# Gate matrix split in two: scatter-add through DRAM for the first 128 tokens, one-hot matmuls for the other 128, with the SBUF layout, schedule and loads that go with it

A Trainium2 kernel in raw Bass, reviewed for correctness before it was run.

## The reference

~~~python
import math
import jax, jax.numpy as jnp
from jax import lax
import numpy as np
D_MODEL = 1024
BATCH = 1
SEQ = 256
DEPTH = 1
GRID_W = 64
N_DIFF_HEADS = 4
DIFF_HEAD_DIM = 64
DIFF_V_DIM = 2 * DIFF_HEAD_DIM
ROPE_THETA = 500000.0
ROPE_DIM = DIFF_HEAD_DIM // 4
Q_BLOCK = 128
N_NA_HEADS = 8
NA_HEAD_DIM = 64
NA_KR_MAX = 8
NA_KC = 16
A_QK_W = N_DIFF_HEADS * 2 * DIFF_HEAD_DIM
A_V_W = N_DIFF_HEADS * DIFF_V_DIM
B_W = N_NA_HEADS * NA_HEAD_DIM
IN_W = 2 * A_QK_W + A_V_W + 3 * B_W + 2 * D_MODEL
PEER_HEADS = 8
PEER_N_KEYS = 128
PEER_N_EXPERTS = PEER_N_KEYS * PEER_N_KEYS
PEER_QUERY_DIM = 256
PEER_TOPK = 16
PEER_TOKEN_BLOCK = 128
EPS = 1e-6
kernel_name = "hybrid_diffattn_natten_peer_block"
def rmsnorm(x, g):
    xf = x.astype(jnp.float32)
    y = xf * lax.rsqrt(jnp.mean(xf * xf, axis=-1, keepdims=True) + EPS)
    return (y * g.astype(jnp.float32)).astype(x.dtype)
def rope_tables(seq_len):
    inv_freq = ROPE_THETA ** (-jnp.arange(0, ROPE_DIM, 2, dtype=jnp.float32) / ROPE_DIM)
    ang = jnp.arange(seq_len, dtype=jnp.float32)[:, None] * inv_freq[None, :]
    return jnp.cos(ang), jnp.sin(ang)
def apply_partial_rope(x, cos, sin):
    xr, xp = x[..., :ROPE_DIM], x[..., ROPE_DIM:]
    half = ROPE_DIM // 2
    x1, x2 = xr[..., :half], xr[..., half:]
    c, s = cos.astype(x.dtype), sin.astype(x.dtype)
    rot = jnp.concatenate([x1 * c - x2 * s, x2 * c + x1 * s], axis=-1)
    return jnp.concatenate([rot, xp], axis=-1)
def differential_attention(q, k, v, lam, lam_init, subln_g):
    B, S, _ = v.shape
    H, d = N_DIFF_HEADS, DIFF_HEAD_DIM
    q = q.reshape(B, S, H, 2, d).transpose(0, 2, 3, 1, 4)
    k = k.reshape(B, S, H, 2, d).transpose(0, 2, 3, 1, 4)
    v = v.reshape(B, S, H, DIFF_V_DIM).transpose(0, 2, 1, 3)
    cos, sin = rope_tables(S)
    q = apply_partial_rope(q, cos, sin) * (d ** -0.5)
    k = apply_partial_rope(k, cos, sin)
    n_blocks = S // Q_BLOCK
    qb = q.reshape(B, H, 2, n_blocks, Q_BLOCK, d).transpose(3, 0, 1, 2, 4, 5)
    lam_v = lam.astype(v.dtype)
    def block(q_blk):
        s = jnp.einsum('bhmqd,bhmkd->bhmqk', q_blk, k).astype(jnp.float32)
        p = jax.nn.softmax(s, axis=-1).astype(v.dtype)
        a = p[:, :, 0] - lam_v * p[:, :, 1]
        return jnp.einsum('bhqk,bhkv->bhqv', a, v)
    o = lax.map(block, qb)
    o = o.transpose(1, 0, 3, 2, 4).reshape(B, S, H, DIFF_V_DIM)
    o = rmsnorm(o, subln_g) * (1.0 - lam_init)
    return o.reshape(B, S, H * DIFF_V_DIM)
def neighbourhood_attention(q, k, v, rpb):
    B, S, _ = q.shape
    H, d = N_NA_HEADS, NA_HEAD_DIM
    rows = S // GRID_W
    kr = min(NA_KR_MAX, rows)
    def to_grid(t):
        return t.reshape(B, rows, GRID_W, H, d).transpose(0, 3, 1, 2, 4)
    qg = to_grid(q) * (d ** -0.5)
    kg, vg = to_grid(k), to_grid(v)
    cols = jnp.arange(GRID_W)
    col_start = jnp.clip(cols - NA_KC // 2, 0, GRID_W - NA_KC)
    col_idx = col_start[:, None] + jnp.arange(NA_KC)[None, :]
    col_bias_idx = col_idx - cols[:, None] + (NA_KC - 1)
    def row_block(r):
        rs = jnp.clip(r - kr // 2, 0, rows - kr)
        k_rows = lax.dynamic_slice_in_dim(kg, rs, kr, axis=2)
        v_rows = lax.dynamic_slice_in_dim(vg, rs, kr, axis=2)
        k_nb = k_rows[:, :, :, col_idx, :]
        v_nb = v_rows[:, :, :, col_idx, :]
        q_r = lax.dynamic_index_in_dim(qg, r, axis=2, keepdims=False)
        row_bias_idx = rs + jnp.arange(kr) - r + (NA_KR_MAX - 1)
        bias = rpb[:, row_bias_idx[:, None, None], col_bias_idx[None, :, :]]
        bias = bias.transpose(0, 2, 1, 3)
        s = jnp.einsum('bhcd,bhicjd->bhcij', q_r, k_nb) + bias[None]
        s = s.astype(jnp.float32).reshape(B, H, GRID_W, kr * NA_KC)
        p = jax.nn.softmax(s, axis=-1).astype(v.dtype).reshape(B, H, GRID_W, kr, NA_KC)
        return jnp.einsum('bhcij,bhicjd->bhcd', p, v_nb)
    o = lax.map(row_block, jnp.arange(rows))
    return o.transpose(1, 0, 3, 2, 4).reshape(B, S, H * d)
def peer_ffn(x, w_query, sub_keys, expert_u, expert_v):
    B, S, D = x.shape
    TB, PH, K = PEER_TOKEN_BLOCK, PEER_HEADS, PEER_TOPK
    xt = x.reshape(B * S // TB, TB, D)
    def block(xb):
        q = (xb @ w_query).reshape(TB, PH, 2, PEER_QUERY_DIM // 2)
        s = jnp.einsum('thpd,hpkd->thpk', q, sub_keys).astype(jnp.float32)
        v_half, i_half = lax.top_k(s, K)
        cand = v_half[:, :, 0, :, None] + v_half[:, :, 1, None, :]
        cidx = i_half[:, :, 0, :, None] * PEER_N_KEYS + i_half[:, :, 1, None, :]
        top_s, pos = lax.top_k(cand.reshape(TB, PH, K * K), K)
        idx = jnp.take_along_axis(cidx.reshape(TB, PH, K * K), pos, axis=-1)
        g = jax.nn.softmax(top_s, axis=-1).astype(xb.dtype)
        u = expert_u[idx]
        a = jax.nn.gelu(jnp.einsum('td,thkd->thk', xb, u), approximate=False)
        return jnp.einsum('thk,thkd->td', g * a, expert_v[idx])
    return lax.map(block, xt).reshape(B, S, D)
def setup_inputs(seed: int = 0) -> dict:
    key = jax.random.key(seed)
    ks = jax.random.split(key, 20)
    f32 = jnp.float32
    nrm = lambda k, shape, scale: jax.random.normal(k, shape, f32) * scale
    return {
        "x": nrm(ks[0], (BATCH, SEQ, D_MODEL), 1.0),
        "w_in": nrm(ks[1], (DEPTH, D_MODEL, IN_W), D_MODEL ** -0.5),
        "w_proj_a": nrm(ks[2], (DEPTH, A_V_W, D_MODEL), A_V_W ** -0.5),
        "w_proj_b": nrm(ks[3], (DEPTH, B_W, D_MODEL), B_W ** -0.5),
        "w_out": nrm(ks[4], (DEPTH, D_MODEL, D_MODEL), D_MODEL ** -0.5),
        "norm_mix": 1.0 + nrm(ks[5], (DEPTH, D_MODEL), 0.02),
        "norm_ffn": 1.0 + nrm(ks[6], (DEPTH, D_MODEL), 0.02),
        "norm_final": 1.0 + nrm(ks[7], (D_MODEL,), 0.02),
        "lambda_q1": nrm(ks[8], (DEPTH, DIFF_HEAD_DIM), 0.1),
        "lambda_k1": nrm(ks[9], (DEPTH, DIFF_HEAD_DIM), 0.1),
        "lambda_q2": nrm(ks[10], (DEPTH, DIFF_HEAD_DIM), 0.1),
        "lambda_k2": nrm(ks[11], (DEPTH, DIFF_HEAD_DIM), 0.1),
        "diff_subln": 1.0 + nrm(ks[12], (DEPTH, DIFF_V_DIM), 0.02),
        "na_rpb": nrm(ks[13], (DEPTH, N_NA_HEADS, 2 * NA_KR_MAX - 1, 2 * NA_KC - 1), 0.1),
        "peer_w_query": nrm(ks[14], (DEPTH, D_MODEL, PEER_HEADS * PEER_QUERY_DIM), D_MODEL ** -0.5),
        "peer_sub_keys": nrm(ks[15], (DEPTH, PEER_HEADS, 2, PEER_N_KEYS, PEER_QUERY_DIM // 2), (PEER_QUERY_DIM // 2) ** -0.5),
        "peer_u": nrm(ks[16], (DEPTH, PEER_N_EXPERTS, D_MODEL), D_MODEL ** -0.5),
        "peer_v": nrm(ks[17], (DEPTH, PEER_N_EXPERTS, D_MODEL), 0.5),
    }
def reference(x, w_in, w_proj_a, w_proj_b, w_out, norm_mix, norm_ffn, norm_final,
              lambda_q1, lambda_k1, lambda_q2, lambda_k2, diff_subln, na_rpb,
              peer_w_query, peer_sub_keys, peer_u, peer_v):
    split_points = list(np.cumsum([A_QK_W, A_QK_W, A_V_W, B_W, B_W, B_W, D_MODEL])[:])
    h = x
    for l in range(DEPTH):
        lam_init = 0.8 - 0.6 * math.exp(-0.3 * l)
        lam = (jnp.exp(jnp.sum(lambda_q1[l].astype(jnp.float32) * lambda_k1[l].astype(jnp.float32)))
               - jnp.exp(jnp.sum(lambda_q2[l].astype(jnp.float32) * lambda_k2[l].astype(jnp.float32)))
               + lam_init)
        n = rmsnorm(h, norm_mix[l])
        proj = n @ w_in[l]
        qa, ka, va, qb, kb, vb, ga, gb = jnp.split(proj, split_points, axis=-1)
        y_a = differential_attention(qa, ka, va, lam, lam_init, diff_subln[l])
        y_b = neighbourhood_attention(qb, kb, vb, na_rpb[l])
        merged = (jax.nn.sigmoid(ga) * (y_a @ w_proj_a[l])
                  + jax.nn.sigmoid(gb) * (y_b @ w_proj_b[l]))
        h = h + merged @ w_out[l]
        h = h + peer_ffn(rmsnorm(h, norm_ffn[l]), peer_w_query[l], peer_sub_keys[l],
                         peer_u[l], peer_v[l])
    return rmsnorm(h, norm_final)
_drawn_inputs = setup_inputs
def setup_inputs(seed=0):
    import zlib
    import numpy as np
    out = dict(_drawn_inputs(seed))
    spreads = {}
    factors = {'norm_final': 2.866, 'lambda_k1': 4.413, 'lambda_q2': 4.713}
    for name, (base, spread) in spreads.items():
        noise = np.random.default_rng([zlib.crc32(name.encode()), seed]).standard_normal(out[name].shape)
        drawn = base * np.exp(spread * noise) if base else spread * noise
        out[name] = __import__('jax').numpy.asarray(drawn.astype(out[name].dtype))
    for name, factor in factors.items():
        out[name] = (out[name] * factor).astype(out[name].dtype)
    return out
~~~

## The kernel before

This version passed the check below.

Parts that the change does not touch are left out, as marked.

~~~python
from contextlib import ExitStack
import numpy as np
import concourse.bass as bass
from concourse import mybir
F32 = mybir.dt.float32
F32R = mybir.dt.float32r
U32 = mybir.dt.uint32
ALU = mybir.AluOpType
ACT = mybir.ActivationFunctionType
AX_X = mybir.AxisListType.X
P = 128
T = 256
TB = T // P
D = 1024
C = D // P
DH = 64
HA = 4
HB = 8
GRID_W, KC, KR_MAX = 64, 16, 8
ROWS = T // GRID_W
PH, NK, TOPK = 8, 128, 16
HP = PH * 2
EPS = 1e-6
LAM_INIT = 0.8 - 0.6 * float(np.exp(-0.0))
SCALE = DH ** -0.5
SINK = -3.0e38
MASKED = -1.0e30
T_QA, T_KA, T_VA = 0, HA, 2 * HA
T_QB = 3 * HA
T_KB, T_VB = T_QB + 4, T_QB + 8
T_GATE = T_QB + 12
T_PROJ = T_GATE + 16
T_OUT = T_PROJ + C
T_QUERY = T_OUT + C
T_U = T_QUERY + HP
NE_TILES = NK
T_V = T_U + NE_TILES
T_END = T_V + NE_TILES
RAW = 4
RING = 4
STORE_LAG = 5
LEAD = 3
UNROLL = 8
PIECES = ((0, 0, 512), (0, 512, 1024), (1, 0, 512), (1, 512, 768), (1, 768, 1024))
BY_DVE = 768
BY_BLOCK = 3
UNITS_A, UNITS_B = 8, 8
SLOT_A, SLOT_B = T_QB, T_GATE + 1
DVE_FRONT = (1, T_QUERY + 1)
ROPE_AT = {5: (0, 0), 6: (0, 1), 9: (1, 0), 10: (1, 1)}
BIAS_PARTS = 8
HALF_ROT = DH // 8
ROTATED = [(d + HALF_ROT) % (2 * HALF_ROT) if d < 2 * HALF_ROT else d for d in range(32)]
WARM = 12
N_COL = 2 * C + 1
WHOLE_LAG = 2
HALF = C // 2
RCOL_AT = 6
Y_AT = {T_GATE + 1: 0, T_GATE + 2: 1}
GTOK = 4
GSUB = 2
G_STEPS = T // GTOK
G_FIRST = 39
G_LAST = G_FIRST + (G_STEPS - 1) // 3 * 4 + (G_STEPS - 1) % 3
HOTS = 3
DVE_LO = 18
EXP_AT = 20
TURN_AT = 37
LO_LEAD = 2
SCAN_LAG = 6
TINY = 1.0e-30
SHORT_X, SHORT_Y = 4, 4
N_CAND = SHORT_X * TOPK + (TOPK - SHORT_X) * SHORT_Y
def g_step_at(i):
    at = i - G_FIRST
    if at < 0 or at % 4 == 3:
        return None
    k = at // 4 * 3 + at % 4
    return k if k < G_STEPS else None
CONST = {}
_at = 0
for _name, _n in (("ident", P), ("cos", T), ("sin", T), ("iota16", 16), ("mask", GRID_W)):
    CONST[_name] = (_at, _at + _n)
    _at += _n
N_CONST = _at
def unit_slot(n):
    return SLOT_A + n if n < UNITS_A else SLOT_B + n - UNITS_A
def units_at(slot, lag):
    return [n for n in range(UNITS_A + UNITS_B) if unit_slot(n) + lag == slot]
def token_pair(t):
    return T_VA <= t < T_QB or T_VB <= t < T_GATE
def bank_of(t):
    return (t // 2) % 2 if token_pair(t) else t % 2
def last_use(t):
    return max((x for x in range(t) if bank_of(x) == bank_of(t)), default=None)
def evac_engine(t):
    dve = lambda x: T_QB <= x < T_VB or T_GATE <= x < T_QUERY
    same = [x for x in range(t + 1) if dve(x) == dve(t)]
    return dve(t), len(same)
def act_takings(t):
    return sum(not evac_engine(x)[0] for x in range(t))
def build(nc, stream, vrows, const, keys, bias, lamv, gfin, h1_dram, a_dram, out):
    with ExitStack() as top:
        def psum(name, shape):
            return top.enter_context(nc.psum_tensor(name, shape, F32))
        def sem(name):
            return top.enter_context(nc.semaphore(name))
        def sbs(stack, name, shape, dt=F32):
            return stack.enter_context(nc.sbuf_tensor(name, shape, dt))
        raw = [sbs(top, f"raw{s}", [P, C, P]) for s in range(RAW)]
        whis = sbs(top, "whis", [P, RING, C, P], F32R)
# ... lines 112 to 114 left out
        with ExitStack() as front:
# ... lines 116 to 145 left out
            with ExitStack() as router:
# ... lines 147 to 152 left out
                top_i = sbs(router, "top_i", [P, TB, HP, TOPK], U32)
                top_f = sbs(router, "top_f", [P, TB, HP, TOPK])
                cand = sbs(router, "cand", [P, TB, PH, N_CAND])
                candm = sbs(router, "candm", [P, TB, N_CAND])
                pick_v = sbs(router, "pick_v", [P, TB, PH, TOPK])
                pick_p = sbs(router, "pick_p", [P, 3, TB, PH, TOPK], U32)
                pick_f = sbs(router, "pick_f", [P, 3, TB, PH, TOPK])
                pick_x = sbs(router, "pick_x", [P, 2, TB, PH, TOPK])
                h1tok = sbs(router, "h1tok", [P, TB, D])
                gdiv = sbs(router, "gdiv", [P, T])
                eq = sbs(router, "eq", [P, PH * TOPK, TOPK])
                route = sbs(router, "route", [P, TB, 3, PH, TOPK])
                gsum = sbs(router, "gsum", [P, 2, TB, PH])
        G = sbs(top, "G", [P, T, NK])
        fin = sbs(top, "fin", [P, 12])
        iota = sbs(top, "iota", [P, P])[:]
        with ExitStack() as uphase:
            xhi = sbs(uphase, "xhi", [P, C, T], F32R)
            xlo = sbs(uphase, "xlo", [P, C, T], F32R)
            routeT = sbs(uphase, "routeT", [P, 3, T])
            ghiT = sbs(uphase, "ghiT", [P, T], F32R)
            hot1 = sbs(uphase, "hot1", [P, HOTS, GSUB, P], F32R)
            ghot = sbs(uphase, "ghot", [P, HOTS, GSUB, 2, P], F32R)
            ast = [sbs(uphase, f"ast{s}", [P, T]) for s in range(2)]
        with ExitStack() as vphase:
            htok = sbs(vphase, "htok", [P, TB, D])
            gf = sbs(vphase, "gf", [P, D])
            ghi_more = [sbs(vphase, f"ghi{s}", [P, T], F32R) for s in range(2, RING)]
            glo_more = [sbs(vphase, f"glo{s}", [P, T], F32R) for s in range(2, RING)]
            glo = [sbs(vphase, f"glo{s}", [P, T], F32R) for s in range(2)] + glo_more
            vpad = sbs(vphase, "vpad", [P, 2, T])
            aring = [sbs(vphase, f"aring{s}", [P, T]) for s in range(4)]
            wfull = [sbs(vphase, f"wfull{s}", [P, T]) for s in range(2)]
            ghi = [sbs(vphase, f"ghi{s}", [P, T], F32R) for s in range(2)] + ghi_more
        rows = [raw[s][:].rearrange("p c n -> p (c n)") for s in range(TB)]
        def K(name):
            a, b = CONST[name]
            return cst[:, a:b]
        ident = K("ident")
        pO = [psum("pO0", [P, 512]), psum("pO1", [P, 512])]
        pSS = psum("pSS", [P, 2, 512])
        pS = [pSS[:, 0, :], pSS[:, 1, :]]
        pTT = psum("pTT", [P, 2, 512])
        pT = [pTT[:, 0, :], pTT[:, 1, :]]
# ... lines 197 to 261 left out
        key_scores = sem("key_scores")
        sbank_taken = sem("sbank_taken")
        pick_max = sem("pick_max")
        pick_exp = sem("pick_exp")
        routed = sem("routed")
        route_turned = sem("route_turned")
        gbanks_free = sem("gbanks_free")
        hots_ready = sem("hots_ready")
        low_hots_ready = sem("low_hots_ready")
        g_done = sem("g_done")
        g_copied = sem("g_copied")
        a_stored = [sem(f"a_stored{s}") for s in range(2)]
        a_landed = [sem(f"a_landed{s}") for s in range(4)]
        final_landed = sem("final_landed")
        w_ready = sem("w_ready")
        ghi_ready = sem("ghi_ready")
        glo_ready = sem("glo_ready")
        acc_done = sem("acc_done")
        h2_ready = sem("h2_ready")
# ... lines 281 to 290 left out
        def _(sp):
            def load_x(q):
                at = slice(N_COL + 2 * q * T if q else 0, N_COL + (2 * q + 2) * T)
                sp.dma_start(xcol[:, at], const["xcol"][:, at]).then_inc(x_landed[q], 16)
            sp.dma_start(raw[0][:, 0:HALF, :], stream[0, :, 0:HALF, :]).then_inc(head_landed, 16)
            sp.dma_start(raw[0][:, HALF:C, :], stream[0, :, HALF:C, :]).then_inc(raw_landed[0], 16)
            load_x(2)
            load_x(3)
            for t in range(1, 3):
                sp.dma_start(raw[t][:], stream[t]).then_inc(raw_landed[t], 16)
            sp.dma_start(cst[:], const["cst"]).then_inc(const_landed, 16)
            sp.dma_start(raw[3][:], stream[3]).then_inc(raw_landed[3], 16)
            sp.dma_start(rtmp[:, :, 0:2 * DH], lamv.to_broadcast([P, 2, 2 * DH])).then_inc(const_landed, 16)
            sp.dma_start(iota, const["count"]).then_inc(const_landed, 16)
            def load(t, s, row):
                sp.wait_ge(lo_ready, t - RAW + 1)
                sp.dma_start(raw[s][:], row).then_inc(raw_landed[s], 16)
            for t in range(RAW, 4 * RAW):
                load(t, t % RAW, stream[t])
                if t >= 2 * RAW:
                    part = t - 2 * RAW
                    at = (slice(None), part // 4, slice(part % 4 * 2, part % 4 * 2 + 2))
                    sp.dma_start(biasm[at], bias[at]).then_inc(bias_landed, 16)
            with sp.Fori(4, T_QUERY // RAW + 1) as g:
                for s in range(RAW):
                    load(g * RAW + s, s, stream[bass.ds(g * RAW + s, 1)])
            sp.wait_ge(tile_done, T_OUT)
            sp.dma_start(keysT[:], keys).then_inc(keys_landed, 16)
            with sp.Fori(T_QUERY // RAW + 1, T_U // RAW) as g:
                for s in range(RAW):
                    load(g * RAW + s, s, stream[bass.ds(g * RAW + s, 1)])
            sp.wait_ge(h1_taken, 4)
            sp.dma_start(h1_dram, h1tok[:]).then_inc(h1_stored, 16)
            def store(i, s2):
                sp.wait_ge(evac_act, i + (act_takings(T_U) + 1))
                sp.dma_start(a_dram[i] if isinstance(i, int) else a_dram[bass.ds(i, 1)], ast[s2][:]).then_inc(a_stored[s2], 16)
            for t in range(T_U, T_V):
                load(t, t % RAW, stream[t])
                if t >= T_U + STORE_LAG:
                    store(t - T_U - STORE_LAG, (t - T_U - STORE_LAG) % 2)
            for s in range(RAW):
                load(T_V + s, s, vrows[s:s + 1])
                i = NE_TILES + s - STORE_LAG
                store(i, i % 2)
                if i == G_LAST:
                    sp.wait_ge(g_done, 2 * G_STEPS)
                    for q in range(4):
                        sp.wait_ge(a_stored[q % 2], 16 * (q // 2 + 1))
                        sp.dma_start(aring[q][:], a_dram[q]).then_inc(a_landed[q], 16)
            def load_v(i, s):
                row = vrows[i] if isinstance(i, int) else vrows[bass.ds(i, 1)]
                sp.wait_ge(lo_ready, i + (T_V - RAW + 1))
                sp.dma_start(raw[s][:], row).then_inc(raw_landed[s], 16)
            def load_a(i, s):
                sp.wait_ge(w_ready, i - 3)
                sp.dma_start(aring[s][:], a_dram[bass.ds(i, 1)] if not isinstance(i, int) else a_dram[i]).then_inc(a_landed[s], 16)
            for s in range(RAW):
                load_v(RAW + s, s)
                i = NE_TILES + RAW + s - STORE_LAG
                if i < NE_TILES:
                    store(i, i % 2)
                sp.wait_ge(a_stored[s % 2], 16 * ((RAW + s) // 2 + 1))
                load_a(RAW + s, s)
            for s in range(2):
                sp.wait_ge(a_stored[s], 16 * (NE_TILES // 2))
            sp.wait_ge(tile_done, T_V)
            sp.wait_ge(h1_stored, 16)
            sp.dma_start(gf[:], gfin.to_broadcast([P, D])).then_inc(final_landed, 16)
            sp.dma_start(htok[:], h1_dram).then_inc(final_landed, 16)
            with sp.Fori(2, NE_TILES // RAW) as g:
                for s in range(RAW):
                    load_v(g * RAW + s, s)
                    load_a(g * RAW + s, s)
            for j, (b, lo, hi) in enumerate(((0, 0, 512), (1, 0, BY_DVE // 2), (1, BY_DVE // 2, BY_DVE))):
                sp.wait_ge(out_ready, min(j + 1, 2))
                sp.dma_start(out[:, b, lo:hi], rows[b][:, lo:hi]).then_inc(out_stored, 16)
            sp.wait_ge(out_stored, 16 * 5)
        @block.gpsimd
        def _(pool):
            pool.memset(ones[:], 1.0).then_inc(ones_ready, 1)
            def low(t, s):
                pool.wait_ge(hi_ready, t)
                pool.tensor_tensor(wlo[s], raw[s][:], whi[s].bitcast(F32), ALU.subtract).then_inc(lo_ready, 1)
            pool.wait_ge(lo_ready, T_QUERY + 1)
            for t in range(T_QUERY + 1, T_U + DVE_LO):
                low(t, t % RING)
        @block.scalar
        def _(act):
            def hi(t, s, turn):
                act.wait_ge(raw_landed[s], turn * 16)
                if not (isinstance(t, int) and t < RING):
                    act.wait_ge(tile_done, t - RING + 1)
                act.activation(whi[s], raw[s][:], ACT.Copy).then_inc(hi_ready, 1)
            def landings(t):
                return t // RAW + 1
            def hi_at(t):
# ... lines 387 to 399 left out
            for q in range(2):
                at = slice(N_COL + 2 * q * T if q else 0, N_COL + (2 * q + 2) * T)
                act.dma_start(xcol[:, at], const["xcol"][:, at]).then_inc(x_landed[q], 16)
            act.preload_act_table(ACT.Sqrt)
            for c in range(C):
# ... lines 405 to 409 left out
            for half in range(2):
                part = slice(half * HALF, (half + 1) * HALF)
                act.wait_ge(raw_landed[1], 16)
                act.activation(whi[1][:, part], raw[1][:, part], ACT.Copy).then_inc(hi_ready if half else second_hi, 1)
            hi_at(2)
            raw_copy(0)
            act.activation(gates[:, 0:C // 2, :], xT[:, 0:C // 2, :], ACT.Square).then_inc(squares, 1)
            hi_at(3)
            for k in range(T_PROJ):
# ... lines 419 to 438 left out
                for n in units_at(k - 1, 3):
                    if n < UNITS_A:
                        act.wait_ge(pv_done, n + 1)
                        act.activation(gates[:, n // 2, n % 2 * P:(n % 2 + 1) * P], pM[n % 2][:, 0:P], ACT.Square, accum_out=ssA[:, 1, n:n + 1])
                        act.activation(oA[:, n // HA, n % HA, :], pM[n % 2][:, 0:P], ACT.Copy).then_inc(pv_taken, 1)
                    else:
                        act.wait_ge(pv_done, n + 1)
                        act.activation(yhi[:, HA + (n - UNITS_A) % HA, (n - UNITS_A) // HA * P:((n - UNITS_A) // HA + 1) * P], pM[n % 2][:, 0:P], ACT.Copy).then_inc(yb_hi, 1)
                for n in units_at(k, 1):
                    if n >= UNITS_A:
# ... lines 449 to 515 left out
            def u_tile(i):
# ... lines 517 to 523 left out
                if i == EXP_AT:
                    act.wait_ge(pick_max, 1)
                    act.activation(route[:, :, 2, :, :], route[:, :, 2, :, :], ACT.Exp).then_inc(pick_exp, 1)
                    act.preload_act_table(ACT.Gelu)
                k = g_step_at(i)
# ... lines 529 to 534 left out
            def w_hi(i, s):
                act.wait_ge(w_ready, i + 1)
                if not (isinstance(i, int) and i < 2):
                    act.wait_ge(tile_done, i + (T_V - RING + 1))
                act.activation(ghi[s % RING][:], wfull[s % 2][:], ACT.Copy).then_inc(ghi_ready, 1)
            for i in range(NE_TILES):
                u_tile(i)
# ... lines 542 to 572 left out
            act.wait_ge(fin_ms, 2)
            act.activation(fin[:, 9:10], fin[:, 4:5], ACT.Sqrt, scale=1.0 / D, bias=fin[:, 8:9]).then_inc(fin_root, 1)
            rows_scaled(1, BY_DVE, fin[:, 10:11])
        @block.vector
        def _(dve):
            order = [0]
            def mark(ins):
                order[0] += 1
                ins.then_inc(dve_order, 1)
# ... lines 582 to 648 left out
            def y_parts(j, t):
# ... lines 650 to 656 left out
                at = (slice(None), slice(0, HA), slice(j * P, (j + 1) * P))
                dve.tensor_tensor(ylo[at], yf[:], yhi[at].bitcast(F32), ALU.subtract).then_inc(y_lo, 1)
            bview = biasm[:].rearrange("p b h (r c) -> p b (h r) c", c=GRID_W)
            tables = mfull
            def rope(half, part):
                raws = qkT[:, half * HA:(half + 1) * HA, :]
                turned = oB[:].rearrange("p b h v -> p (b h v)")
# ... lines 664 to 671 left out
                else:
                    link(dve.tensor_tensor(raws, raws, tables[:, 0, :].unsqueeze(1).to_broadcast([P, HA, T]), ALU.mult))
                    dve.tensor_tensor(raws, raws, turned3, ALU.add).then_inc(roped, 1)
                    dve.wait_ge(roped, half + 1)
            for k in range(T_PROJ + 1):
# ... lines 677 to 691 left out
                if T_QB <= k < T_VB or T_GATE <= k < T_PROJ:
                    dve.wait_ge(tile_done, k + 1)
                    taken = qkT[:, k - T_QB + 8, :] if k < T_VB else gates[:, k - T_GATE, :]
                    dve.tensor_tensor(taken, pO[k % 2][:, 0:T], rstd[:], ALU.mult).then_inc(evac_dve, 1)
                for n in units_at(k - 1, 3):
                    if n >= UNITS_A:
                        pair_low(n)
                for n in units_at(k, 1):
                    dve.wait_ge(exp_done, 2 * (n + 1))
                    if n < UNITS_A:
# ... lines 702 to 705 left out
                        dve.scalar_tensor_tensor(dif[:, n % 2, :], prob[:, n % 2, 0, :], rz[:, n, 0:1], rtmp[:, 0, :],
                                                 ALU.mult, ALU.add).then_inc(dif_ready, 1)
                        dve.wait_ge(dif_ready, n + 1)
                    else:
                        dve.reciprocal(rz[:, n, :], zs[:, n, :]).then_inc(inverse_ready, 1)
                for n in units_at(k, 0):
# ... lines 712 to 714 left out
                    else:
# ... lines 716 to 720 left out
                        dve.scalar_tensor_tensor(prob[:, n % 2, :, :], pSS[:, :, 0:T], SCALE,
                                                 biasm[:, b, 2 * h:2 * h + 2, :], ALU.mult, ALU.add).then_inc(scores_taken, 1)
                        dve.wait_ge(scores_taken, n - UNITS_A + 1)
                        dve.tensor_reduce(nmx[:, n, :], prob[:, n % 2, :, :], AX_X, ALU.max, negate=True).then_inc(max_ready, 1)
# ... lines 725 to 728 left out
                if T_VB <= k < T_GATE:
                    dve.wait_ge(bias_landed, 16 * BIAS_PARTS)
                    for part in (2 * (k - T_VB), 2 * (k - T_VB) + 1):
                        view = bview[:, part // ROWS, (part % ROWS) * HB:(part % ROWS + 1) * HB, :]
                        dve.tensor_tensor(view, view, K("mask").unsqueeze(1).to_broadcast([P, HB, GRID_W]), ALU.add).then_inc(bias_masked, 1)
                if k == T_GATE - 1:
                    dve.wait_ge(pv_taken, UNITS_A)
                    flat = oA[:].rearrange("p b h v -> p (b h) v")
                    dve.tensor_scalar(ssA[:, 0, :], ssA[:, 1, :], 1.0 / P, EPS, ALU.mult, ALU.add).then_inc(ya_meansq, 1)
                    dve.wait_ge(ya_root, 1)
                    link(dve.reciprocal(ssA[:, 1, :], ssA[:, 0, :]))
                    dve.tensor_tensor(flat, flat, ssA[:, 1, :].unsqueeze(2).to_broadcast([P, TB * HA, P]), ALU.mult).then_inc(y_ready, 1)
                if k in Y_AT:
                    y_parts(Y_AT[k], k + LEAD)
            for k in range(T_PROJ, T_OUT):
# ... lines 744 to 746 left out
                link(dve.scalar_tensor_tensor(mtmp[:, 0, :], gates[:, j, :], 1.0, pO[k % 2][:, 0:T], ALU.add, ALU.mult))
                dve.scalar_tensor_tensor(mtmp[:, 1, :], gates[:, C + j, :], 1.0, pO[k % 2][:, T:2 * T], ALU.add, ALU.mult).then_inc(evac_dve, 1)
                dve.wait_ge(evac_dve, evac_engine(k)[1])
                dve.tensor_tensor(mfull[:, j % 2, :], mtmp[:, 0, :], mtmp[:, 1, :], ALU.add).then_inc(m_full, 1)
                if k < T_OUT - 1:
                    low_front(k + LEAD)
# ... lines 753 to 765 left out
            for k in range(T_OUT, T_QUERY):
                j = k - T_OUT
                dve.wait_ge(tile_done, k + 1)
                dve.scalar_tensor_tensor(xT[:, j, :], pO[k % 2][:, 0:T], 0.5, xT[:, j, :], ALU.mult, ALU.add).then_inc(evac_dve, 1)
                dve.wait_ge(evac_dve, evac_engine(k)[1])
                low_front(k + LEAD)
# ... lines 772 to 774 left out
            def top16_both(vals, idx, src, work):
                first = [mark(dve.max(vals[b][:, 0:8], src[b])) for b in range(TB)]
                left = []
                for b in range(TB):
                    dve.wait_ge(dve_order, first[b])
                    dve.max_index(idx[b][:, 0:8], vals[b][:, 0:8], src[b])
                    left.append(mark(dve.match_replace(work[b], vals[b][:, 0:8], src[b], SINK)))
                second = []
                for b in range(TB):
                    dve.wait_ge(dve_order, left[b])
                    second.append(mark(dve.max(vals[b][:, 8:16], work[b])))
                done = None
                for b in range(TB):
                    dve.wait_ge(dve_order, second[b])
                    done = mark(dve.max_index(idx[b][:, 8:16], vals[b][:, 8:16], work[b]))
                return done
# ... lines 791 to 794 left out
            for k in range(T_QUERY, T_U):
# ... lines 796 to 806 left out
                if j == 2:
                    dve.wait_ge(rstd_turned, 2)
                    dve.tensor_copy(rcol[:], pM[1][:, 0:TB * P].rearrange("p (b n) -> p b n", b=TB)[:, :, 0:1].rearrange("p b o -> p (b o)")).then_inc(rcol_ready, 1)
                if j >= SCAN_LAG:
                    best_keys(j - SCAN_LAG)
            for hp in range(HP - SCAN_LAG, HP):
                found = best_keys(hp)
            dve.wait_ge(dve_order, found)
            pairs = top_v[:].rearrange("p b (h q) k -> p b h q k", q=2)
            for b in range(TB):
# ... lines 817 to 821 left out
                found = mark(dve.tensor_tensor(cand[:, b, :, split:N_CAND].rearrange("p h (x y) -> p h x y", y=SHORT_Y),
                                               first[:, :, SHORT_X:TOPK].unsqueeze(3).to_broadcast([P, PH, TOPK - SHORT_X, SHORT_Y]),
                                               second[:, :, 0:SHORT_Y].unsqueeze(2).to_broadcast([P, PH, TOPK - SHORT_X, SHORT_Y]), ALU.add))
            dve.wait_ge(dve_order, found)
            for h in range(PH):
                found = top16_both([pick_v[:, b, h, :] for b in range(TB)], [pick_p[:, 0, b, h, :] for b in range(TB)],
                                   [cand[:, b, h, :] for b in range(TB)], [candm[:, b, :] for b in range(TB)])
            dve.wait_ge(dve_order, found)
            dve.tensor_tensor(route[:, :, 2], pick_v[:], pick_v[:, :, :, 0:1].to_broadcast([P, TB, PH, TOPK]), ALU.subtract).then_inc(pick_max, 1)
            dve.tensor_copy(top_f[:], top_i[:])
            dve.tensor_scalar(pick_p[:, 1], pick_p[:, 0], 4, None, ALU.logical_shift_right)
# ... lines 833 to 836 left out
            low_w(at_lo)
            dve.wait_ge(dve_order, found)
            link(dve.scalar_tensor_tensor(pick_x[:, 0], pick_f[:, 2], float(SHORT_X - split // SHORT_Y), pick_f[:, 1], ALU.add, ALU.max))
            link(dve.tensor_scalar(pick_f[:, 1], pick_x[:, 0], float(SHORT_Y), float(split - SHORT_X * SHORT_Y), ALU.mult, ALU.add))
# ... lines 841 to 844 left out
            for b in range(TB):
                for q in range(2):
                    found = mark(dve.tensor_tensor(eq[:], pick_x[:, q, b].rearrange("p h k -> p (h k)").unsqueeze(2).to_broadcast([P, PH * TOPK, TOPK]),
                                                   K("iota16").unsqueeze(1).to_broadcast([P, PH * TOPK, TOPK]), ALU.is_equal))
                    low_w(at_lo + 1)
                    dve.wait_ge(dve_order, found)
                    found = mark(dve.tensor_tensor(e4, e4, keys_of[:, b, :, q, :].unsqueeze(2).to_broadcast([P, PH, TOPK, TOPK]), ALU.mult))
                    low_w(at_lo + 2)
                    low_w(at_lo + 3)
                    dve.wait_ge(dve_order, found)
                    found = mark(dve.tensor_reduce(route[:, b, q].rearrange("p h k -> p (h k)"), eq[:], AX_X, ALU.add))
                    low_w(at_lo + 4)
                    low_w(at_lo + 5)
                    dve.wait_ge(dve_order, found)
                    at_lo += 5
            dve.wait_ge(pick_exp, 1)
            link(dve.tensor_reduce(gsum[:, 0], route[:, :, 2], AX_X, ALU.add))
            link(dve.reciprocal(gsum[:, 1], gsum[:, 0]))
            dve.tensor_tensor(route[:, :, 2], route[:, :, 2], gsum[:, 1].unsqueeze(3).to_broadcast([P, TB, PH, TOPK]), ALU.mult).then_inc(routed, 1)
            low_w(at_lo + 1)
            for b in range(TB):
                dve.wait_ge(route_turned, b + 1)
                found = mark(dve.tensor_copy(routeT[:, :, b * P:(b + 1) * P], pM[b][:, 0:3 * P].rearrange("p (a t) -> p a t", a=3)))
            dve.wait_ge(dve_order, found)
            whole, ratio = routeT[:, 2, :], gdiv[:]
            dve.tensor_copy(ghiT[:], whole).then_inc(gbanks_free, 1)
            dve.wait_ge(gbanks_free, 1)
            link(dve.tensor_scalar(ratio, ghiT[:].bitcast(F32), TINY, None, ALU.max))
            link(dve.reciprocal(ratio, ratio))
            link(dve.tensor_tensor(whole, whole, ghiT[:].bitcast(F32), ALU.subtract))
            dve.tensor_tensor(whole, whole, ratio, ALU.mult).then_inc(gbanks_free, 1)
            dve.wait_ge(gbanks_free, 2)
            def one_hots(u):
# ... lines 878 to 883 left out
                for tok in range(GSUB):
                    at = slice(u * GSUB + tok, u * GSUB + tok + 1)
                    last = dve.tensor_scalar(ghot[:, u % HOTS, tok, 0, :], iota, routeT[:, 0, at], ghiT[:, at].bitcast(F32), ALU.is_equal, ALU.mult)
                last.then_inc(hots_ready, 1)
            def add_low(k):
                dve.wait_ge(g_copied, k + 1)
                at = G[:, k * GTOK:(k + 1) * GTOK, :]
                dve.tensor_tensor(at, pG[k % 2][:].rearrange("p b (t h i) -> p (b t) h i", t=GSUB, h=2)[:, :, 1], at, ALU.add).then_inc(gbanks_free, 1)
            def weights(i, s, turn):
                dve.wait_ge(a_landed[s], turn * 16)
                mine = G[:, :, i:i + 1] if isinstance(i, int) else G[:, :, bass.ds(i, 1)]
                dve.tensor_tensor(wfull[s % 2][:], aring[s][:], mine.rearrange("p t o -> p (t o)"), ALU.mult).then_inc(w_ready, 1)
            def low(i, s):
                dve.wait_ge(w_ready, i + 1)
                dve.wait_ge(ghi_ready, i + 1)
                dve.tensor_tensor(glo[s % RING][:], wfull[s % 2][:], ghi[s % RING][:].bitcast(F32), ALU.subtract).then_inc(glo_ready, 1)
            def v_low(i, s):
                dve.wait_ge(hi_ready, i + T_V)
                dve.tensor_tensor(wlo[s], raw[s][:], whi[s].bitcast(F32), ALU.subtract).then_inc(lo_ready, 1)
            def next_parts(i, s, turn):
                dve.wait_ge(glo_ready, i + 1)
                if not isinstance(i, int) or i + 2 < NE_TILES:
                    weights(i + 2, (s + 2) % 4, turn)
                low(i + 1, s + 1)
                if not isinstance(i, int) or i + LEAD < NE_TILES:
                    v_low(i + LEAD, (s + LEAD) % RING)
            at_lo += 2
            one_hots(0)
            one_hots(1)
            low_w(at_lo)
            for i in range(G_FIRST, NE_TILES):
                before, ahead = g_step_at(i - 1), g_step_at(i + 1)
                if ahead is not None:
                    one_hots(2 * ahead)
                if before is not None:
                    add_low(before)
                low_w(T_U + i + LO_LEAD)
                if ahead is not None:
                    one_hots(2 * ahead + 1)
                if i == G_LAST + 1:
                    dve.wait_ge(gbanks_free, 2 + G_STEPS)
                    dve.wait_ge(g_done, 2 * G_STEPS)
                if i == NE_TILES - 3:
                    weights(0, 0, 1)
# ... lines 928 to 937 left out
            def residual(j):
                b, lo, hi = PIECES[j]
                dve.wait_ge(acc_done, j + 1)
                dve.tensor_tensor(htok[:, b, lo:hi], ends[j], htok[:, b, lo:hi], ALU.add).then_inc(h2_ready, 1)
            def gained(j):
                b, lo, hi = PIECES[j]
                dve.wait_ge(h2_ready, j + 1)
                dve.tensor_tensor(rows[b][:, lo:hi], htok[:, b, lo:hi], gf[:, lo:hi], ALU.mult).then_inc(gained_out, 1)
            def rows_scaled(b, hi, inverse):
                dve.wait_ge(fin_inverse, b + 1)
                dve.wait_ge(gained_out, 5 if b else 2)
                dve.tensor_scalar(rows[b][:, 0:hi], rows[b][:, 0:hi], inverse, None, ALU.mult).then_inc(out_ready, 1)
            dve.wait_ge(tile_done, T_V + NE_TILES - BY_BLOCK)
            link(dve.tensor_tensor(htok[:, 1, 512:D], acc[1][1], htok[:, 1, 512:D], ALU.add))
# ... lines 952 to 955 left out
            dve.wait_ge(fin_sum, 2)
            dve.scalar_tensor_tensor(fin[:, 5:6], fin[:, 0:1], D * EPS, fin[:, 1:2], ALU.add, ALU.add).then_inc(fin_ms, 1)
            dve.wait_ge(fin_root, 1)
            dve.reciprocal(fin[:, 7:8], fin[:, 6:7]).then_inc(fin_inverse, 1)
# ... lines 960 to 965 left out
            link(dve.scalar_tensor_tensor(fin[:, 11:12], fin[:, 2:3], D * EPS, fin[:, 3:4], ALU.add, ALU.add))
            dve.tensor_scalar(fin[:, 8:9], fin[:, 11:12], 1.0 / D, None, ALU.mult).then_inc(fin_ms, 1)
            gained(3)
            gained(4)
# ... lines 970 to 973 left out
        def _(pe):
# ... lines 975 to 1016 left out
            def scores(n):
# ... lines 1018 to 1034 left out
                last.then_inc(scores_done, 1)
            def turn(n):
                if n >= 2:
                    pe.wait_ge(turned_taken, n - 1)
# ... lines 1039 to 1169 left out
            def score_keys(hp):
                if hp == 0:
                    pe.wait_ge(keys_landed, 16)
                if hp >= 2:
                    pe.wait_ge(sbank_taken, hp - 1)
                pe.wait_ge(evac_act, evac_engine(T_QUERY + hp)[1])
                last = None
                for b in range(TB):
# ... lines 1178 to 1203 left out
            def g_tokens(k, p):
# ... lines 1205 to 1211 left out
                last.then_inc(g_done, 1)
            def turn_route(b):
                last = None
                for a in range(3):
                    last = pe.transpose(pM[b][:, a * P:(a + 1) * P], route[:, b, a].rearrange("p h k -> p (h k)"), ident)
                last.then_inc(route_turned, 1)
            for i in range(NE_TILES):
                if i == TURN_AT:
                    pe.wait_ge(routed, 1)
                    turn_route(0)
                    turn_route(1)
                k = g_step_at(i)
                s = (T_U + i) % RING
                tile_wait(T_U + i)
                if k is None:
                    tile(s, i % 2, xhi, xlo).then_inc(tile_done, 1)
                else:
                    for half in range(2):
                        last = None
# ... lines 1231 to 1238 left out
                if i < 2:
                    score_keys(HP - 2 + i)
            pe.wait_ge(gbanks_free, 2 + G_STEPS)
            def v_terms(s, b):
                vh = whi[s].rearrange("p c n -> p (c n)")
# ... lines 1244 to 1270 left out
                for n in range(RING, RING + UNROLL):
                    v_tile(g * UNROLL + n, n % RING)
            v_tile(NE_TILES - RING, 0, closed=(1, 1))
            v_last_tiles()
def constants():
    c = np.zeros((P, N_CONST), np.float32)
    def put(name, a):
        c[:, CONST[name][0]:CONST[name][1]] = a
    put("ident", np.eye(P, dtype=np.float32))
    put("iota16", np.arange(16, dtype=np.float32)[None, :])
    rope = DH // 4
    half = rope // 2
    inv = (np.float32(500000.0) ** (-np.arange(0, rope, 2, dtype=np.float32) / np.float32(rope))).astype(np.float32)
    ang = (np.arange(T, dtype=np.float32)[:, None] * inv[None, :]).astype(np.float32)
    cos = np.ones((P, T), np.float32)
    sin = np.zeros((P, T), np.float32)
    for m in range(2):
        for d in range(rope):
            p = m * DH + d
# ... lines 1290 to 1298 left out
def kernel(x, w_in, w_proj_a, w_proj_b, w_out, norm_mix, norm_ffn, norm_final,
# ... lines 1300 to 1321 left out
    nc = bacc.Bacc("TRN2", target_bir_lowering=False, num_devices=1)
    arrays, aps = {}, {}
    for name, a in (("stream", stream), ("vrows", vrows), ("xcol", xcol), ("consts", constants()), ("count", count),
                    ("keys", keys), ("bias", bias), ("lamv", lamv), ("gfin", np.asarray(norm_final).reshape(1, D))):
        a = np.ascontiguousarray(a)
        arrays[f"in_{name}"] = a
        aps[name] = nc.dram_tensor(f"in_{name}", a.shape, mybir.dt.from_np(a.dtype), kind="ExternalInput").ap()
    h1_dram = nc.dram_tensor("h1_scratch", (P, TB, D), F32).ap()
    a_dram = nc.dram_tensor("a_scratch", (NE_TILES, P, T), F32).ap()
    out = nc.dram_tensor("out_0", (P, TB, D), F32, kind="ExternalOutput").ap()
    build(nc, aps["stream"], aps["vrows"], {"xcol": aps["xcol"], "cst": aps["consts"], "count": aps["count"]}, aps["keys"], aps["bias"],
          aps["lamv"], aps["gfin"], h1_dram, a_dram, out)
    r = run_bass_kernel_spmd(nc, [arrays], core_ids=[0])
    y = np.asarray(r.results[0]["out_0"])
    return y.transpose(1, 0, 2).reshape(1, T, D)
~~~

## The change

The change halves the TensorE and VectorE work of building the dense gate matrix `G`. Tokens 128–255 still go through one-hot matmuls. For tokens 0–127, GpSimd scatter-adds each gate into a zeroed DRAM scratch `g_dram` laid out as [expert tile, expert row, token]. The V phase streams that scratch back through `gring` beside `aring`. The 32 G steps are spread over the U tiles, and `routeT`, `ghiT` and `gdiv` shrink to one block.

~~~diff
--- before.py
+++ after.py
@@ -58,11 +58,13 @@
 RCOL_AT = 6
 Y_AT = {T_GATE + 1: 0, T_GATE + 2: 1}
 GTOK = 4
 GSUB = 2
-G_STEPS = T // GTOK
+G_STEPS = P // GTOK
 G_FIRST = 39
-G_LAST = G_FIRST + (G_STEPS - 1) // 3 * 4 + (G_STEPS - 1) % 3
+G_LAST = G_FIRST + (G_STEPS - 1) // 3 * 8 + (G_STEPS - 1) % 3 * 3
+ZERO_PARTS = 32
+ZERO_COLS = NK * NK // ZERO_PARTS
 HOTS = 3
 DVE_LO = 18
 EXP_AT = 20
 TURN_AT = 37
@@ -72,15 +74,15 @@
 SHORT_X, SHORT_Y = 4, 4
 N_CAND = SHORT_X * TOPK + (TOPK - SHORT_X) * SHORT_Y
 def g_step_at(i):
     at = i - G_FIRST
-    if at < 0 or at % 4 == 3:
+    if at < 0 or at % 8 not in (0, 3, 6):
         return None
-    k = at // 4 * 3 + at % 4
+    k = at // 8 * 3 + at % 8 // 3
     return k if k < G_STEPS else None
 CONST = {}
 _at = 0
-for _name, _n in (("ident", P), ("cos", T), ("sin", T), ("iota16", 16), ("mask", GRID_W)):
+for _name, _n in (("ident", P), ("cos", T), ("sin", T), ("iota16", 16), ("mask", GRID_W), ("part", 1)):
     CONST[_name] = (_at, _at + _n)
     _at += _n
 N_CONST = _at
 def unit_slot(n):
@@ -98,9 +100,9 @@
     same = [x for x in range(t + 1) if dve(x) == dve(t)]
     return dve(t), len(same)
 def act_takings(t):
     return sum(not evac_engine(x)[0] for x in range(t))
-def build(nc, stream, vrows, const, keys, bias, lamv, gfin, h1_dram, a_dram, out):
+def build(nc, stream, vrows, const, keys, bias, lamv, gfin, h1_dram, a_dram, g_dram, out):
     with ExitStack() as top:
         def psum(name, shape):
             return top.enter_context(nc.psum_tensor(name, shape, F32))
         def sem(name):
@@ -158,20 +160,25 @@
                 pick_p = sbs(router, "pick_p", [P, 3, TB, PH, TOPK], U32)
                 pick_f = sbs(router, "pick_f", [P, 3, TB, PH, TOPK])
                 pick_x = sbs(router, "pick_x", [P, 2, TB, PH, TOPK])
                 h1tok = sbs(router, "h1tok", [P, TB, D])
-                gdiv = sbs(router, "gdiv", [P, T])
+                gdiv = sbs(router, "gdiv", [P, P])
+                gtmp = sbs(router, "gtmp", [P, PH * TOPK])
                 eq = sbs(router, "eq", [P, PH * TOPK, TOPK])
                 route = sbs(router, "route", [P, TB, 3, PH, TOPK])
                 gsum = sbs(router, "gsum", [P, 2, TB, PH])
-        G = sbs(top, "G", [P, T, NK])
+        G = sbs(top, "G", [P, P, NK])
+        held = sbs(top, "held", [P, T - P, NK])
+        gring = [held[:, s, :] for s in range(4)]
+        goff = held[:, P - 2, :].bitcast(U32)
+        gval = held[:, P - 1, :].rearrange("p (h k) -> p h k", h=PH)
         fin = sbs(top, "fin", [P, 12])
         iota = sbs(top, "iota", [P, P])[:]
         with ExitStack() as uphase:
             xhi = sbs(uphase, "xhi", [P, C, T], F32R)
             xlo = sbs(uphase, "xlo", [P, C, T], F32R)
-            routeT = sbs(uphase, "routeT", [P, 3, T])
-            ghiT = sbs(uphase, "ghiT", [P, T], F32R)
+            routeT = sbs(uphase, "routeT", [P, 3, P])
+            ghiT = sbs(uphase, "ghiT", [P, P], F32R)
             hot1 = sbs(uphase, "hot1", [P, HOTS, GSUB, P], F32R)
             ghot = sbs(uphase, "ghot", [P, HOTS, GSUB, 2, P], F32R)
             ast = [sbs(uphase, f"ast{s}", [P, T]) for s in range(2)]
         with ExitStack() as vphase:
@@ -183,8 +190,11 @@
             vpad = sbs(vphase, "vpad", [P, 2, T])
             aring = [sbs(vphase, f"aring{s}", [P, T]) for s in range(4)]
             wfull = [sbs(vphase, f"wfull{s}", [P, T]) for s in range(2)]
             ghi = [sbs(vphase, f"ghi{s}", [P, T], F32R) for s in range(2)] + ghi_more
+        zeros = ghot[:].rearrange("p u t h i -> p (u t h i)").bitcast(F32)[:, 0:ZERO_COLS]
+        g_parts = g_dram.rearrange("(n p f) o -> n p (f o)", p=P, f=ZERO_COLS)
+        g_tiles = g_dram.rearrange("(n p f) o -> n p (f o)", p=P, f=P)
         rows = [raw[s][:].rearrange("p c n -> p (c n)") for s in range(TB)]
         def K(name):
             a, b = CONST[name]
             return cst[:, a:b]
@@ -267,8 +277,13 @@
         route_turned = sem("route_turned")
         gbanks_free = sem("gbanks_free")
         hots_ready = sem("hots_ready")
         low_hots_ready = sem("low_hots_ready")
+        zeros_ready = sem("zeros_ready")
+        g_zeroed = sem("g_zeroed")
+        offsets_ready = sem("offsets_ready")
+        gates_ready = sem("gates_ready")
+        g_scattered = sem("g_scattered")
         g_done = sem("g_done")
         g_copied = sem("g_copied")
         a_stored = [sem(f"a_stored{s}") for s in range(2)]
         a_landed = [sem(f"a_landed{s}") for s in range(4)]
@@ -310,9 +325,14 @@
                 if t >= 2 * RAW:
                     part = t - 2 * RAW
                     at = (slice(None), part // 4, slice(part % 4 * 2, part % 4 * 2 + 2))
                     sp.dma_start(biasm[at], bias[at]).then_inc(bias_landed, 16)
-            with sp.Fori(4, T_QUERY // RAW + 1) as g:
+            sp.wait_ge(zeros_ready, 1)
+            with sp.Fori(0, ZERO_PARTS // RAW) as g:
+                for s in range(RAW):
+                    load(g * RAW + (s + 4 * RAW), s, stream[bass.ds(g * RAW + (s + 4 * RAW), 1)])
+                    sp.dma_start(g_parts[bass.ds(g * RAW + s, 1)], zeros).then_inc(g_zeroed, 16)
+            with sp.Fori(4 + ZERO_PARTS // RAW, T_QUERY // RAW + 1) as g:
                 for s in range(RAW):
                     load(g * RAW + s, s, stream[bass.ds(g * RAW + s, 1)])
             sp.wait_ge(tile_done, T_OUT)
             sp.dma_start(keysT[:], keys).then_inc(keys_landed, 16)
@@ -331,20 +351,23 @@
             for s in range(RAW):
                 load(T_V + s, s, vrows[s:s + 1])
                 i = NE_TILES + s - STORE_LAG
                 store(i, i % 2)
-                if i == G_LAST:
+                if s == 1:
                     sp.wait_ge(g_done, 2 * G_STEPS)
+                    sp.wait_ge(g_scattered, 16 * PH * TOPK)
                     for q in range(4):
                         sp.wait_ge(a_stored[q % 2], 16 * (q // 2 + 1))
                         sp.dma_start(aring[q][:], a_dram[q]).then_inc(a_landed[q], 16)
+                        sp.dma_start(gring[q], g_tiles[q]).then_inc(a_landed[q], 16)
             def load_v(i, s):
                 row = vrows[i] if isinstance(i, int) else vrows[bass.ds(i, 1)]
                 sp.wait_ge(lo_ready, i + (T_V - RAW + 1))
                 sp.dma_start(raw[s][:], row).then_inc(raw_landed[s], 16)
             def load_a(i, s):
                 sp.wait_ge(w_ready, i - 3)
                 sp.dma_start(aring[s][:], a_dram[bass.ds(i, 1)] if not isinstance(i, int) else a_dram[i]).then_inc(a_landed[s], 16)
+                sp.dma_start(gring[s], g_tiles[bass.ds(i, 1)] if not isinstance(i, int) else g_tiles[i]).then_inc(a_landed[s], 16)
             for s in range(RAW):
                 load_v(RAW + s, s)
                 i = NE_TILES + RAW + s - STORE_LAG
                 if i < NE_TILES:
@@ -367,14 +390,25 @@
             sp.wait_ge(out_stored, 16 * 5)
         @block.gpsimd
         def _(pool):
             pool.memset(ones[:], 1.0).then_inc(ones_ready, 1)
+            pool.memset(zeros, 0.0).then_inc(zeros_ready, 1)
             def low(t, s):
                 pool.wait_ge(hi_ready, t)
                 pool.tensor_tensor(wlo[s], raw[s][:], whi[s].bitcast(F32), ALU.subtract).then_inc(lo_ready, 1)
             pool.wait_ge(lo_ready, T_QUERY + 1)
             for t in range(T_QUERY + 1, T_U + DVE_LO):
                 low(t, t % RING)
+            pool.wait_ge(g_zeroed, 16 * ZERO_PARTS)
+            pool.wait_ge(offsets_ready, 1)
+            pool.wait_ge(gates_ready, 1)
+            for h in range(PH):
+                if h:
+                    pool.wait_ge(g_scattered, 16 * TOPK * h)
+                for k in range(TOPK):
+                    n = h * TOPK + k
+                    pool.indirect_dma_start(g_dram, bass.IndirectOffsetOnAxis(goff[:, n:n + 1], 0), gval[:, h, k:k + 1], None,
+                                            compute_op=ALU.add).then_inc(g_scattered, 16)
         @block.scalar
         def _(act):
             def hi(t, s, turn):
                 act.wait_ge(raw_landed[s], turn * 16)
@@ -856,17 +890,20 @@
                     low_w(at_lo + 4)
                     low_w(at_lo + 5)
                     dve.wait_ge(dve_order, found)
                     at_lo += 5
+                if b == 0:
+                    flat = [route[:, 0, q].rearrange("p h k -> p (h k)") for q in range(2)]
+                    link(dve.tensor_scalar(gtmp[:], flat[1], float(P), K("part"), ALU.mult, ALU.add))
+                    dve.scalar_tensor_tensor(goff, flat[0], float(NK * P), gtmp[:], ALU.mult, ALU.add).then_inc(offsets_ready, 1)
             dve.wait_ge(pick_exp, 1)
             link(dve.tensor_reduce(gsum[:, 0], route[:, :, 2], AX_X, ALU.add))
             link(dve.reciprocal(gsum[:, 1], gsum[:, 0]))
-            dve.tensor_tensor(route[:, :, 2], route[:, :, 2], gsum[:, 1].unsqueeze(3).to_broadcast([P, TB, PH, TOPK]), ALU.mult).then_inc(routed, 1)
+            dve.tensor_tensor(route[:, 1, 2], route[:, 1, 2], gsum[:, 1, 1].unsqueeze(2).to_broadcast([P, PH, TOPK]), ALU.mult).then_inc(routed, 1)
+            dve.tensor_tensor(gval, route[:, 0, 2], gsum[:, 1, 0].unsqueeze(2).to_broadcast([P, PH, TOPK]), ALU.mult).then_inc(gates_ready, 1)
             low_w(at_lo + 1)
-            for b in range(TB):
-                dve.wait_ge(route_turned, b + 1)
-                found = mark(dve.tensor_copy(routeT[:, :, b * P:(b + 1) * P], pM[b][:, 0:3 * P].rearrange("p (a t) -> p a t", a=3)))
-            dve.wait_ge(dve_order, found)
+            dve.wait_ge(route_turned, 1)
+            link(dve.tensor_copy(routeT[:], pM[1][:, 0:3 * P].rearrange("p (a t) -> p a t", a=3)))
             whole, ratio = routeT[:, 2, :], gdiv[:]
             dve.tensor_copy(ghiT[:], whole).then_inc(gbanks_free, 1)
             dve.wait_ge(gbanks_free, 1)
             link(dve.tensor_scalar(ratio, ghiT[:].bitcast(F32), TINY, None, ALU.max))
@@ -889,11 +926,12 @@
                 dve.wait_ge(g_copied, k + 1)
                 at = G[:, k * GTOK:(k + 1) * GTOK, :]
                 dve.tensor_tensor(at, pG[k % 2][:].rearrange("p b (t h i) -> p (b t) h i", t=GSUB, h=2)[:, :, 1], at, ALU.add).then_inc(gbanks_free, 1)
             def weights(i, s, turn):
-                dve.wait_ge(a_landed[s], turn * 16)
+                dve.wait_ge(a_landed[s], turn * 32)
                 mine = G[:, :, i:i + 1] if isinstance(i, int) else G[:, :, bass.ds(i, 1)]
-                dve.tensor_tensor(wfull[s % 2][:], aring[s][:], mine.rearrange("p t o -> p (t o)"), ALU.mult).then_inc(w_ready, 1)
+                dve.tensor_tensor(wfull[s % 2][:, 0:P], aring[s][:, 0:P], gring[s], ALU.mult)
+                dve.tensor_tensor(wfull[s % 2][:, P:T], aring[s][:, P:T], mine.rearrange("p t o -> p (t o)"), ALU.mult).then_inc(w_ready, 1)
             def low(i, s):
                 dve.wait_ge(w_ready, i + 1)
                 dve.wait_ge(ghi_ready, i + 1)
                 dve.tensor_tensor(glo[s % RING][:], wfull[s % 2][:], ghi[s % RING][:].bitcast(F32), ALU.subtract).then_inc(glo_ready, 1)
@@ -907,8 +945,9 @@
                 low(i + 1, s + 1)
                 if not isinstance(i, int) or i + LEAD < NE_TILES:
                     v_low(i + LEAD, (s + LEAD) % RING)
             at_lo += 2
+            dve.wait_ge(g_zeroed, 16 * ZERO_PARTS)
             one_hots(0)
             one_hots(1)
             low_w(at_lo)
             for i in range(G_FIRST, NE_TILES):
@@ -1217,9 +1256,8 @@
                 last.then_inc(route_turned, 1)
             for i in range(NE_TILES):
                 if i == TURN_AT:
                     pe.wait_ge(routed, 1)
-                    turn_route(0)
                     turn_route(1)
                 k = g_step_at(i)
                 s = (T_U + i) % RING
                 tile_wait(T_U + i)
@@ -1276,8 +1314,9 @@
     c = np.zeros((P, N_CONST), np.float32)
     def put(name, a):
         c[:, CONST[name][0]:CONST[name][1]] = a
     put("ident", np.eye(P, dtype=np.float32))
+    put("part", np.arange(P, dtype=np.float32)[:, None])
     put("iota16", np.arange(16, dtype=np.float32)[None, :])
     rope = DH // 4
     half = rope // 2
     inv = (np.float32(500000.0) ** (-np.arange(0, rope, 2, dtype=np.float32) / np.float32(rope))).astype(np.float32)
@@ -1327,10 +1366,11 @@
         arrays[f"in_{name}"] = a
         aps[name] = nc.dram_tensor(f"in_{name}", a.shape, mybir.dt.from_np(a.dtype), kind="ExternalInput").ap()
     h1_dram = nc.dram_tensor("h1_scratch", (P, TB, D), F32).ap()
     a_dram = nc.dram_tensor("a_scratch", (NE_TILES, P, T), F32).ap()
+    g_dram = nc.dram_tensor("g_scratch", (NK * NK * P, 1), F32).ap()
     out = nc.dram_tensor("out_0", (P, TB, D), F32, kind="ExternalOutput").ap()
     build(nc, aps["stream"], aps["vrows"], {"xcol": aps["xcol"], "cst": aps["consts"], "count": aps["count"]}, aps["keys"], aps["bias"],
-          aps["lamv"], aps["gfin"], h1_dram, a_dram, out)
+          aps["lamv"], aps["gfin"], h1_dram, a_dram, g_dram, out)
     r = run_bass_kernel_spmd(nc, [arrays], core_ids=[0])
     y = np.asarray(r.results[0]["out_0"])
     return y.transpose(1, 0, 2).reshape(1, T, D)
~~~

## The check

The check is the build for the chip, then a run in the instruction-level simulator with its race detector on. The run must end, and the outputs must be finite and agree with the reference within bounds. The ways it can end:

A. it passes
B. a data race: two accesses to the same memory (SBUF, PSUM or DRAM) that nothing orders, a PSUM bank conflict among them
C. a semaphore race: a wait that different increments can meet, or an increment or clear that is not ordered with a wait and can change what the wait sees
D. deadlock or hang: instructions wait on each other for ever, whether the build finds the cycle, the simulator stops, or the run times out
E. NaN or inf turns up in an output or on the way
F. wrong values: finite, but they differ from the reference by more than the check allows
G. a read of memory that was never written or still holds another tile's data, or an access out of bounds
H. the build refuses the kernel: no space, an operand or instruction that the hardware rules do not allow, or a check of the builder such as low-precision accumulation
I. the chip stops the program with an error

## The review, before the run

**Scatter addresses: safe.** `goff` is i0·16384 + i1·128 + p, at most 2097151, which is exact in fp32. `g_tiles[n]` reads n·16384 + p·128 + f. That matches `G[:, :, i]`, with the first key index as the tile and the second as the partition.

**Scatter concurrency: probably safe.** Within one head the 16 chosen experts differ, and p separates the tokens, so the 16 DMAs in flight touch distinct elements. Across heads an expert can repeat, and `pool.wait_ge(g_scattered, 16 * TOPK * h)` waits for everything issued so far. The Trainium skill's page on DMA bandwidth and descriptors asks for exactly that wait between accumulates on the same bytes. A detector that treats an indirect destination as the whole tensor would still object.

**Zeroing: safe.**
- The loop runs 8 × 4 = 32 DMAs, so `g_zeroed` reaches 512 = `16 * ZERO_PARTS`.
- Pool waits for that before scattering, and DVE waits before `one_hots(0)` overwrites `ghot`.
- Stream loads cover t = 16..47, then 48..59, as before.

**G schedule: safe.** Step 31 falls at at = 83, so i = 122 = `G_LAST`. `add_low(31)` runs at i = 123, before the wait for `gbanks_free` ≥ 34. Each step's one-hots are made one tile ahead.

**Ring loads: safe.** Two DMAs of 16 per turn meet `turn * 32`. Reloads wait for `w_ready` ≥ i-3, so no later increment can fill a wait. The first multiply in `weights` carries no increment, but the second follows it on the same engine.

**Deadlock: none found.** SP blocks at `s == 1` after `store(124)`. PE tile 124 needs nothing from DVE at or after i = 125, where `weights(0, 0, 1)` waits. Pool's scatter needs nothing later from SP.

**Phase overlays: least trust.** `uphase` and `vphase` start at the same SBUF address. Bytes per partition from that base:

| buffer | before | after |
|---|---|---|
| `routeT` | 16384–19456 | 16384–17920 |
| `ghiT` | 19456–20480 | 17920–18432 |
| `hot1` | 20480–23552 | 18432–21504 |
| `ghot` | 23552–29696 | 21504–27648 |
| `ast0` | 29696–30720 | 27648–28672 |
| `ast1` | 30720–31744 | 28672–29696 |

`vphase` is unchanged:
- `htok`, `gf` and the four "more" tiles end at 16384.
- `glo0/1` end at 18432, `vpad` at 20480, `aring` at 24576 and `wfull` at 26624.
- `ghi0` is 26624–27648 and `ghi1` is 27648–28672.

Before, `vphase` ended 1024 bytes below `ast0`. Shrinking `routeT` and `ghiT` moved `ast` down by 2048 while `vpad` kept its 2048, so `ghi1` now occupies exactly the bytes of `ast0`.

The last user of `ast0` is `store(126, 0)`, a DMA that reads it into `a_dram[126]`. SP issues it at s = 3 of the `T_V` loop. ACT writes `ghi1` in `w_hi(1)`, whose only wait is `act.wait_ge(w_ready, i + 1)`, because the `tile_done` wait is skipped for i < 2.

`w_ready` = 2 follows from `a_landed[1]`. SP issues those loads at s = 1, before `store(126)`, and of the stores it waits only for `a_stored` of stores 0–3. Reusing `ast1` for tile 127 concerns `a_stored[1]`, not `a_stored[0]`. The only shown wait for `a_stored[0]` = 1024 is SP's, before `htok` and `gf`, far too late for `w_hi(1)`. The old layout gave ACT no reason to wait for this store. So the DMA read of `ast0` and the ACT write of `ghi1` are unordered.

The other overlays hold. `aring`, `wfull` and `ghi0` fall on `hot1`/`ghot` and follow the `g_done` wait. `glo0/1` fall on `routeT`/`ghiT`, which DVE and, in `low_hots`, ACT read; DVE writes them after its own `g_done` wait. `goff`/`gval` sit in the last KiB of `held`, which the router should not reach, though its base is not shown.

**Numerics: safe.** Block 0 gates stay plain fp32 sums.

Chances: A 0.11, B 0.74, C 0.01, D 0.03, E 0.01, F 0.05, G 0.02, H 0.02, I 0.01.

Forecast: B

## The result

The version failed with a data race.

~~~text
RaceCondition: Single-core race (core 0)
WRITE(ghi1) without proper synchronization with prior op READ(ast0) that updates a_stored0 to 1024, but this WRITE only waited on a_stored0 >= 1008. The prior op is SDMA packets on HWDGE queue of SP (qSPDynamicHW) engines 0,1,2,3,4,5,6,7,8,9,10,11,12,13,14,15 (#386 on engine 0).
Prior Instruction I-793 :  SP DMACopy wait:S[evac_act]>=159 out=[dt.float32@a_scratch_set+4128768:[[256, 128], [1, 256]]] in=[dt.float32@ast0_set:[[256, 128], [1, 256]]] queue=qSPDynamicHW mode=Copy oob_is_err=True cce_op=AluOpType.bypass single_packet=False ant_dge_precooked=True  update:S[a_stored0]+=16
Current Instruction I-3004 : ACT Activation wait:S[w_ready]>=2 out=[dt.float32r@ghi1_set:[[256, 128], [1, 256]]] in=[dt.float32@wfull1_set:[[256, 128], [1, 256]], 0, 1, 0] func=ActivationFunctionType.Copy  update:S[ghi_ready]++1
~~~

## The repair

A later version passed the same check. Against the failing version:

~~~diff
--- before.py
+++ after.py
@@ -172,18 +172,19 @@
         goff = held[:, P - 2, :].bitcast(U32)
         gval = held[:, P - 1, :].rearrange("p (h k) -> p h k", h=PH)
         fin = sbs(top, "fin", [P, 12])
         iota = sbs(top, "iota", [P, P])[:]
         with ExitStack() as uphase:
             xhi = sbs(uphase, "xhi", [P, C, T], F32R)
             xlo = sbs(uphase, "xlo", [P, C, T], F32R)
             routeT = sbs(uphase, "routeT", [P, 3, P])
             ghiT = sbs(uphase, "ghiT", [P, P], F32R)
+            upad = sbs(uphase, "upad", [P, 2, T])
             hot1 = sbs(uphase, "hot1", [P, HOTS, GSUB, P], F32R)
             ghot = sbs(uphase, "ghot", [P, HOTS, GSUB, 2, P], F32R)
             ast = [sbs(uphase, f"ast{s}", [P, T]) for s in range(2)]
         with ExitStack() as vphase:
             htok = sbs(vphase, "htok", [P, TB, D])
             gf = sbs(vphase, "gf", [P, D])
             ghi_more = [sbs(vphase, f"ghi{s}", [P, T], F32R) for s in range(2, RING)]
             glo_more = [sbs(vphase, f"glo{s}", [P, T], F32R) for s in range(2, RING)]
             glo = [sbs(vphase, f"glo{s}", [P, T], F32R) for s in range(2)] + glo_more
~~~

## Why

The fault is an SBUF overlay that the shrinking of two other buffers brought about. `uphase` and `vphase` are stacks opened one after the other, so both start at the same address. Offsets here are bytes per partition from that address.

In the failing version `xhi` and `xlo` take 16384 bytes. `routeT` (`[P, 3, P]`) then ends at 17920, `ghiT` (`[P, P]`) at 18432, `hot1` at 21504 and `ghot` at 27648. `ast0` is 27648–28672.

The `vphase` list is unchanged: `htok`, `gf` and the four "more" tiles end at 16384, `glo0/1` at 18432, `vpad` at 20480, `aring` at 24576 and `wfull` at 26624. `ghi0` is 26624–27648 and `ghi1` is 27648–28672. So `ghi1` and `ast0` are the same bytes.

Before the change `routeT` took 3072 bytes and `ghiT` 1024. `ast0` then began at 29696, which is 1024 past the end of `vphase`. The change removed 1536 + 512 = 2048 bytes below `ast`.

The message fits this account.
- The read writes to `a_scratch_set+4128768`, and 4128768 = 126·128·256, so it is `store(126, 0)`.
- `act_takings(T_U)` is 32, because 40 of the 72 earlier tiles are taken by VectorE. The wait is therefore 126 + 32 + 1 = 159, as printed.
- Tile 126 is the 64th even tile, so its store raises `a_stored[0]` to 64·16 = 1024.
- ACT is known to have waited only for 1008, which is 63 stores. That is the count needed before tile 126 may overwrite `ast0`. The line that waits for it is left out, so this reading is an inference.

The events run as follows.
- ACT fills `ast0` with tile 126. SP issues the store at s = 3 of its `T_V` loop.
- At s = 1 SP has already issued the loads that let VectorE reach `w_ready` = 2.
- ACT executes `w_hi(1)`. Its only wait is `act.wait_ge(w_ready, i + 1)`, since the `tile_done` wait is skipped for `i < 2`. It writes `ghi1` over bytes that the DMA may still be reading.
- SP's own wait for 1024, `sp.wait_ge(a_stored[s], 16 * (NE_TILES // 2))`, stands later in its program. It stands before the loads of `gf` and `htok` and the remaining `load_a` reads of `a_dram`, and gives ACT nothing before `w_hi(1)`.

The repair has one working line, `upad = sbs(uphase, "upad", [P, 2, T])`, which adds 2·256·4 = 2048 bytes before `hot1`. `hot1` is then 20480–23552, `ghot` 23552–29696, `ast0` 29696–30720 and `ast1` 30720–31744. `vphase` still ends at 28672, so no `vphase` buffer touches `ast`. `upad` lies under `vpad`, 18432–20480.

This cures the race rather than hiding it, because the two instructions no longer share memory. It adds no wait. `ghi0` and `ghi1` now both lie over `ghot`, whose matmul reads end before `g_done` reaches 64. SP waits for that before it loads `aring`, and `w_ready` depends on those loads.

The scatter, zeroing, doubled ring loads and new G schedule are unchanged in the later version, which passed. None of them is the cause.

Another cure would be a wait by ACT for `a_stored[0]` ≥ 1024 before `w_hi(1)`; it was not run. The evidence does not show whether the bytes were really overwritten in time to change a value.

## On a chip

It could do harm on a chip: if ACT's write landed before the DMA had read `ast0`, part of `a_dram[126]` would hold values of `ghi1`, and the output would be wrong with no error. This rests on the code and on the Trainium skill's page on DMA bandwidth and descriptors, which gives the completion semaphore as the ordering a kernel author has. Whether the timing would let it happen is not shown.

## The review in hindsight

The review was right in letter and in cause. The deciding step was to lay out both phases in bytes, before and after, although the diff does not touch a line of `vphase` or the `ast` line. That gave "`ghi1` now occupies exactly the bytes of `ast0`".

The review then asked which order the old layout had supplied: "The old layout gave ACT no reason to wait for this store." It counted the last user of `ast0` as `store(126, 0)`. It also kept `a_stored[1]`, which concerns tile 127's slot, apart from `a_stored[0]`. The tool names the same two instructions and the same 1024.

Its reservation about an indirect destination being treated as the whole tensor did not come true: the later version passed with the scatter unchanged.

## What to carry to other kernels

When a buffer in one of two stacks that share an address range changes size, recompute the byte ranges of that buffer and of every later buffer in its stack and compare them with the other stack, even where its lines are unchanged. For each new overlap, find the last reader of the old buffer, outgoing DMAs included, and the wait by which the new writer knows that it has finished. The size of an unrelated buffer can be what keeps two phases apart, and reducing it can undo that; here the repair put the lost bytes back as padding.
